# A change to a kernel

A Trainium2 kernel in raw Bass. Each change is traced through the code before it is run; then its result is given, and at the end why.

## The inputs

From the reference program:

~~~python
D_MODEL = 1024
BATCH = 1
SEQ = 256
DEPTH = 1
D_RNN = 1024
N_RNN_BLOCKS = 16
RNN_BLOCK = D_RNN // N_RNN_BLOCKS
CONV_WIDTH = 4
LRU_C = 8.0
N_HEADS = 16
N_KV_HEADS = 4
HEAD_DIM = 64
ROT_DIM = HEAD_DIM // 4
ROPE_THETA = 500000.0
N_IDX_HEADS = 8
IDX_DIM = 64
IDX_ROT_DIM = IDX_DIM // 4
TOPK_MAX = 256
Q_BLOCK = 128
D_FF = -(-8 * D_MODEL // (3 * 256)) * 256
EPS = 1e-6
IN_SPLITS = (D_RNN, D_RNN, N_HEADS * HEAD_DIM, N_KV_HEADS * HEAD_DIM, N_KV_HEADS * HEAD_DIM,
             N_IDX_HEADS * IDX_DIM, IDX_DIM, N_IDX_HEADS, D_MODEL, D_MODEL)
D_IN = sum(IN_SPLITS)
DEPTH_2 = 2
BLOCK_Q = 128
ROPE_THETA_2 = 10000.0
GRID_W = 64
D_FF_2 = 2816
N_EVEN = (DEPTH_2 + 1) // 2
N_ODD = DEPTH_2 // 2
GMLP_GROUPS = 8
GMLP_GROUP_DIM = 64
GMLP_CHUNK = 128
GMLP_WIDTH = GMLP_GROUPS * GMLP_GROUP_DIM
DIFF_HEADS = 4
DIFF_D = 64
DIFF_V = 2 * DIFF_D
MLA_HEADS = 8
MLA_Q_RANK = 256
MLA_KV_RANK = 128
MLA_NOPE = 64
MLA_ROPE = 32
MLA_V = 64
GQA_Q_HEADS = 8
GQA_KV_HEADS = 2
def setup_inputs(seed=0):
    out = dict(first_inputs(seed))
    for name, value in second_inputs(seed + 1).items():
        if name != "x":
            out[name + "_2"] = value
    return out
def setup_inputs(seed=0):
    import zlib
    import numpy as np
    out = dict(_drawn_inputs(seed))
    spreads = {}
    factors = {'rg_b_a': 8.0,
     'rg_b_x': 8.0,
     'ffn1_norm_2': 8.0,
     'ffn2_norm_2': 8.0,
     'ev_norm_2': 4.751,
     'ev_sgu_norm_2': 8.0,
     'ev_b_s_2': 8.0,
     'ev_q_norm_2': 8.0,
     'ev_k_norm_2': 8.0,
     'ev_lam_q1_2': 64.0,
     'ev_lam_k1_2': 64.0,
     'ev_lam_q2_2': 8.0,
     'ev_lam_k2_2': 6.014,
     'ev_sub_norm_2': 62.666,
     'od_norm_2': 8.0,
     'od_cq_norm_2': 29.805,
     'od_ckv_norm_2': 31.465,
     'od_mla_q_norm_2': 25.799,
     'od_mla_k_norm_2': 24.071,
     'od_gqa_q_norm_2': 31.326,
     'od_gqa_k_norm_2': 23.097}
    for name, (base, spread) in spreads.items():
        noise = np.random.default_rng([zlib.crc32(name.encode()), seed]).standard_normal(out[name].shape)
        drawn = base * np.exp(spread * noise) if base else spread * noise
        out[name] = __import__('jax').numpy.asarray(drawn.astype(out[name].dtype))
    for name, factor in factors.items():
        out[name] = (out[name] * factor).astype(out[name].dtype)
    return out
~~~

## The kernel

This version passes the check below. Parts that the changes do not touch are left out, as marked.

~~~python
from contextlib import ExitStack
import numpy as np
import concourse.bass as bass
from concourse import mybir
F32 = mybir.dt.float32
F32R = mybir.dt.float32r
I32 = mybir.dt.int32
ALU = mybir.AluOpType
ACT = mybir.ActivationFunctionType
AXX = mybir.AxisListType.X
S = 256
D = 1024
DFF = 2816
EPS = 1e-6
NRAW = 6
NHL = 6
CHUNK = 1024
MASKED = -3.0e38
TAKEN = -3.3e38
BIG = 1.0e30
COLS = {}
ROWS = {}
ROPE = {"idx": (0, 8), "full": (16, 32), "mla": (80, 16), "axial": (112, 32)}
NROPE = 176
def _tables():
    at = 0
# ... lines 27 to 32 left out
    at = 0
# ... lines 34 to 40 left out
def width(o):
    n = 1
    for d in o.shape[1:]:
        n *= d
    return n
class Estimate:
    TABLE = {ACT.Exp: "exp", ACT.Tanh: "exp", ACT.Sqrt: "sqrt", ACT.Gelu_apprx_tanh: "gelu", ACT.Silu: "silu",
             ACT.Ln: "ln"}
    def __init__(self):
        self.table = None
        self.half = False
    def activation(self, o, i, func, bias=None, scale=None, accum_out=None):
        t = 0.14 + 0.00083 * width(o) + (0.1 if accum_out is not None else 0.0)
        table = self.TABLE.get(func)
        if table is not None and table != self.table:
            self.table = table
            t += 1.28
        return t
    def tensor_tensor(self, o, a, b, op):
        return 0.12 + 0.00108 * width(o)
    def scalar_tensor_tensor(self, o, a, s, b, op0, op1, accum_out=None):
        return 0.15 + 0.00112 * width(o)
    def tensor_scalar(self, o, a, s1, s2, op0, op1=None):
        return 0.15 + 0.0006 * width(o)
    def tensor_copy(self, o, a):
        return 0.15 + 0.0011 * width(o)
    def tensor_reduce(self, o, a, axis, op):
        return 0.15 + 0.00108 * width(a)
    def reciprocal(self, o, a):
        return 0.15 + 0.0063 * width(o)
    def tensor_tensor_scan(self, o, a, b, first, op0, op1):
        return 0.15 + 0.0021 * width(o)
    def max(self, o, a):
        return 0.18 + 0.001 * width(a)
    def match_replace(self, o, m, a, v):
        return 0.25 + 0.001 * width(a)
    def memset(self, o, v):
        return 1.0
    def affine_select(self, out, in_, compare_op, fill, base, pattern, channel_multiplier):
        return 0.9
    def matmul(self, o, l, r, start=None, stop=None, skip_group_check=False):
        n = width(o)
        return self.turned(l.shape[0]) + (max(0.108, 0.00045 * n) if l.dtype == F32R else max(0.215, 0.00177 * n))
    def transpose(self, o, i, ident):
        return self.turned(i.shape[0]) + 0.109
    def turned(self, rows):
        was, self.half = self.half, rows <= 64
        return 0.09 if was != self.half else 0.0
class Queues:
    ENGINES = ("pe", "act", "dve", "pool", "sp")
    def __init__(self):
        self.q = {e: [] for e in self.ENGINES}
        self.count = {e: 0 for e in self.ENGINES}
        self.dma_count = {}
        self.at = {e: 0.0 for e in self.ENGINES}
        self.end = {}
        self.bus = 0.0
        self.estimate = Estimate()
    def when(self, *toks):
        return max([self.end.get(t, 0.0) for t in self.flat(toks)], default=0.0)
    def spend(self, eng, fn, waits):
        other = [t for t in self.flat(waits) if t[0] != eng]
        self.at[eng] = max(self.at[eng] + (0.0 if eng == "pe" else 0.02), self.when(other) + 0.1) + fn(self.estimate)
        return self.at[eng] + (0.25 if eng == "pe" else 0.08)
    @staticmethod
    def flat(waits):
        out = []
        for w in waits:
            if w is None:
                continue
            if isinstance(w, tuple) and len(w) == 2 and isinstance(w[0], str):
                out.append(w)
            else:
                out += Queues.flat(w)
        return out
    def op(self, eng, fn, *waits):
        self.count[eng] += 1
        self.q[eng].append((self.flat(waits), fn, eng, 1))
        self.end[(eng, self.count[eng])] = self.spend(eng, fn, waits)
        return (eng, self.count[eng])
    def quiet(self, eng, fn, *waits):
        self.q[eng].append((self.flat(waits), fn, None, 0))
        self.spend(eng, fn, waits)
    def dma(self, eng, sem, dst, src, *waits):
        self.dma_count[sem] = self.dma_count.get(sem, 0) + 16
        self.q[eng].append((self.flat(waits), lambda e: e.dma_start(dst, src), sem, 16))
        self.at[eng] = max(self.at[eng], self.when(waits) + 0.1) + 0.45
        self.bus = max(self.bus, self.at[eng]) + 1.5
        self.end[(sem, self.dma_count[sem])] = self.bus + 2.0
        return (sem, self.dma_count[sem])
    def now(self):
        return [(e, self.count[e]) for e in ("pe", "act", "dve", "pool") if self.count[e]]
# ... lines 133 to 146 left out
    def __init__(self, hi, lo):
        self.hi, self.lo = hi, lo
        self.ready = {}
        self.parts = {}
        self.free = None
    def block(self, k, b):
        return self.parts.get((k, b), self.ready.get(k))
def build(nc, a, out):
    with ExitStack() as ctx:
        def sb(name, shape, dt=F32, c=ctx):
            return c.enter_context(nc.sbuf_tensor(name, shape, dt))
        RW = sb("RW", [128, ROWS["n"]])
        RP = sb("RP", [128, 2, NROPE])
        CO = sb("CO", [128, COLS["n"]])
        SM = sb("SM", [128, 938])
        X = sb("X", [128, 2, D])
        AT0h = sb("AT0h", [128, 8, S], F32R)
        AT0l = sb("AT0l", [128, 8, S], F32R)
        RAW = [sb(f"RAW{i}", [128, CHUNK]) for i in range(NRAW)]
        WH = [sb(f"WH{i}", [128, CHUNK], F32R) for i in range(NHL)]
        WL = [sb(f"WL{i}", [128, CHUNK], F32R) for i in range(NHL)]
        SR = sb("SR", [128, 4, 512])
        ID = sb("ID", [128, 128])
        JK = sb("JK", [128, 2, 512], mybir.dt.bfloat16)
        with ExitStack() as c1:
            FTh = sb("FTh", [128, 22, S], F32R, c1)
            FTl = sb("FTl", [128, 22, S], F32R, c1)
            PGF = sb("PGF", [128, D], F32, c1)
        B1 = {}
        with ExitStack() as c1:
            AR = sb("AR", [128, 8, S], F32, c1)
            AG = sb("AG", [128, 8, S], F32, c1)
# ... lines 179 to 190 left out
            B1["PT"] = sb("PT1", [128, 3, 512], F32, c1)
            B1["QT"] = sb("QT1", [128, 4, 128], F32, c1)
# ... lines 193 to 204 left out
            B2["PT"] = sb("PT2", [128, 4, 512], F32, c1)
            B2["QT"] = sb("QT2", [128, 4, S], F32, c1)
# ... lines 207 to 218 left out
            B3["Q"] = sb("Q3", [128, 2, 768], F32, c1)
# ... lines 220 to 223 left out
            B3["PT"] = sb("PT3", [128, 4, 512], F32, c1)
            B3["QT"] = sb("QT3", [128, 4, S], F32, c1)
# ... lines 226 to 230 left out
        PB = [ctx.enter_context(nc.psum_tensor(f"PB{i}", [128, 512], F32)) for i in range(8)]
        names = ["pe", "act", "dve", "pool", "sp", "d_x", "d_co", "d_rw", "d_rp", "d_id", "d_bd", "d_ws",
                 "d_out", "d_x1", "d_pg"] + [f"d_w{i}" for i in range(NRAW)]
        sems = {n: ctx.enter_context(nc.semaphore("s_" + n)) for n in names}
        def col(name, t):
            i = COLS[name] + t
            return CO[:, i:i + 1]
        def row(name):
            i, n = ROWS[name]
            return RW[:, i:i + n]
        def program(plan):
            Q = Queues()
# ... lines 243 to 246 left out
            ft = Turned(FTh, FTl)
            def small(n):
                i = pos["sm"]
                pos["sm"] += n
                assert pos["sm"] <= 896
                return SM[:, i:i + n]
            banks = [(i, None) for i in range(8)]
            def take():
                i = min(range(len(banks)), key=lambda i: Q.when(banks[i][1]))
                return banks.pop(i)
            def room(n=1):
                while len(banks) < n or sorted(Q.when(t) for _, t in banks)[n - 1] > Q.at["pe"]:
                    yield sorted(Q.when(t) for _, t in banks)[n - 1] if len(banks) >= n else None
            def give(i, *toks):
                banks.append((i, toks))
            later = []
            side = []
            def run_later():
                while later:
                    later.pop(0)()
            due = {}
            def step(g):
                t = next(g)
                due[g] = 0.0 if t is None else t if isinstance(t, float) else Q.when(t)
            def pump():
                for _ in range(3):
                    for g in list(side):
                        if due.get(g, 0.0) <= Q.at["pe"]:
                            try:
                                step(g)
                            except StopIteration:
                                side.remove(g)
                    if not stage.get("fine"):
                        return
            def drain(*gens):
                while any(g in side for g in (gens or side)):
                    onward()
            def onward():
                pump()
                Q.at["pe"] = min([due[g] for g in side if due[g] > Q.at["pe"]], default=Q.at["pe"])
            def backlog():
                return max(Q.at["dve"], Q.at["act"])
            def calm(limit):
                while backlog() > Q.at["pe"] + limit:
                    yield backlog() - limit
            def crew(gens, most, limit):
                waiting, active = list(gens), []
                while waiting or active:
                    for g in list(active):
                        if due[g] <= Q.at["pe"]:
                            try:
                                step(g)
                            except StopIteration:
                                active.remove(g)
                    if waiting and len(active) < most and backlog() <= Q.at["pe"] + limit:
                        g = waiting.pop(0)
                        step(g)
                        active.append(g)
                    yield min([due[g] for g in active], default=Q.at["pe"])
            stage = {"shared": False}
            raw_free = [None] * NRAW
# ... lines 308 to 310 left out
            def load(i):
                if i < len(plan):
                    w, k0, kt, c0, n = plan[i]
                    src = a[w][k0 * 128:(k0 + kt) * 128, c0:c0 + n].rearrange("(t p) n -> p t n", p=128)
                    dst = RAW[i % NRAW][:, 0:kt * n].rearrange("p (t n) -> p t n", t=kt)
                    loaded[i] = Q.dma("sp", f"d_w{i % NRAW}", dst, src, raw_free[i % NRAW])
            highs = []
            def lower(keep):
                while len(highs) > keep:
                    i, m, th = highs.pop(0)
                    raw, hi, lo = RAW[i % NRAW], WH[i % NHL], WL[i % NHL]
                    tl = op("dve", lambda e, o=lo[:, 0:m], s=raw[:, 0:m], h=hi[:, 0:m].bitcast(F32):
                            e.tensor_tensor(o, s, h, ALU.subtract), th, loaded[i], hl_free[i % NHL])
                    raw_free[i % NRAW] = tl
                    ready[i] = (th, tl)
                    load(i + NRAW)
            def prepare(upto):
                while pos["prep"] < min(upto, len(plan)):
                    i = pos["prep"]
                    pos["prep"] += 1
                    m = plan[i][2] * plan[i][4]
                    th = op("act", lambda e, o=WH[i % NHL][:, 0:m], s=RAW[i % NRAW][:, 0:m]: e.activation(o, s, ACT.Copy),
                            loaded[i], hl_free[i % NHL])
                    highs.append((i, m, th))
            def product(w, c0, n, src, tiles, feature_major=False, part=None, carry=None, blocks=0, shift=0, each=None, hooks={}):
                kt = min(8, CHUNK // n)
                opened = part is not None and carry is None
                nb = n // 128 if feature_major else 2
# ... lines 339 to 405 left out
            def turn(dst, t0, n, src, gain, *waits, half=False):
                dst.parts.clear()
                for p in range(t0, t0 + n, 2):
# ... lines 409 to 411 left out
                    for i, t in enumerate(ts):
                        for blk in range(2):
                            o = PB[b][:, i * S + blk * 128:i * S + blk * 128 + 128]
                            tok = op("pe", lambda e, o=o, s=src(blk, t): e.transpose(o, s, ID[:, :]),
                                     waits, free, ("d_id", 16))
                    m = len(ts) * S
                    if gain is None:
# ... lines 419 to 445 left out
            def dve(fn, *waits):
                return op("dve", fn, *waits)
            def rsqrt(v, y, n, tok):
                t = small(n)
                vi, yi, ti = v.bitcast(I32), y.bitcast(I32), t.bitcast(I32)
                k = dve(lambda e: e.tensor_scalar(ti, vi, 1, None, ALU.logical_shift_right), tok)
                k = dve(lambda e: e.tensor_scalar(yi, ti, -1.0, float(0x5F3759DF), ALU.mult, ALU.add), k)
                for _ in range(3):
                    k = dve(lambda e: e.tensor_tensor(t, y, y, ALU.mult), k)
                    k = dve(lambda e: e.scalar_tensor_tensor(t, t, -0.5, v, ALU.mult, ALU.mult), k)
                    k = dve(lambda e: e.scalar_tensor_tensor(y, t, 1.5, y, ALU.add, ALU.mult), k)
                return k
            def rstd(ss, n, width, tok):
                y = small(n)
                k = dve(lambda e: e.tensor_scalar(ss, ss, 1.0 / width, EPS, ALU.mult, ALU.add), tok)
                return y, rsqrt(ss, y, n, k)
            def rope(x1, x2, h, name, t1, t2, *waits):
                at, half = ROPE[name]
                c = RP[:, :, at:at + half].unsqueeze(2).broadcast_to([128, 2, h, half])
                s = RP[:, :, at + half:at + 2 * half].unsqueeze(2).broadcast_to([128, 2, h, half])
                k1 = dve(lambda e: e.tensor_tensor(t1, x1, s, ALU.mult), *waits, ("d_rp", 16))
                k2 = dve(lambda e: e.tensor_tensor(t2, x2, s, ALU.mult), *waits)
                k3 = dve(lambda e: e.tensor_tensor(x1, x1, c, ALU.mult), k1)
                k4 = dve(lambda e: e.tensor_tensor(x2, x2, c, ALU.mult), k2)
                k5 = dve(lambda e: e.tensor_tensor(x1, x1, t2, ALU.subtract), k3)
                return dve(lambda e: e.tensor_tensor(x2, x2, t1, ALU.add), k4, k5)
            def turned_keys(dst, src, heads, d, *waits, scale=1.0):
                toks = []
                for h in range(0, heads, 2):
                    hs = range(h, min(h + 2, heads))
                    b, free = take()
                    for i, x in enumerate(hs):
                        for blk in range(2):
                            o = PB[b][0:d, i * S + blk * 128:i * S + blk * 128 + 128]
                            tok = op("pe", lambda e, o=o, s=src(blk, x): e.transpose(o, s, ID[:, :]),
                                     waits, free, ("d_id", 16))
                    o = dst[0:d, h * S:(h + len(hs)) * S]
                    tok = op("act", lambda e, o=o, s=PB[b][0:d, 0:len(hs) * S]: e.activation(o, s, ACT.Copy, scale=scale),
# ... lines 484 to 487 left out
            def stacked_keys(dst, src, places, *waits):
                toks = []
                for p in range(0, len(places), 2):
                    here = places[p:p + 2]
                    b, free = take()
                    for i in range(len(here)):
                        for blk in range(2):
                            s = src(blk, p + i)
                            o = PB[b][0:s.shape[1], i * S + blk * 128:i * S + blk * 128 + 128]
                            tok = op("pe", lambda e, o=o, s=s: e.transpose(o, s, ID[:, :]), waits, free, ("d_id", 16))
                    for j in range(2):
                        r = slice(64 * j, 64 * j + 64)
                        use = [i for i, pair in enumerate(here) if pair[j] is not None]
                        if use:
                            k0, n = here[use[0]][j], len(use)
                            k = op("act", lambda e, r=r, o=dst[r, k0:k0 + n, j, :],
                                   s=PB[b][r, use[0] * S:(use[0] + n) * S].rearrange("p (i s) -> p i s", s=S):
                                   e.activation(o, s, ACT.Copy), tok, waits)
                            toks.append(k)
                    give(b, k)
                return toks
            def attention(units, d, dv, scale, PT, QT, slots, q, kt, v, kwaits, owaits, bias=None, lam=None, many=None, chosen=None, qs=None, sums=None, late=None, rings=None, first=0):
                ns, npt, nq = len(slots), PT.shape[1], QT.shape[1]
                qt_free, s_free, pt_free, held = rings or ([None] * nq, [None] * ns, [None] * npt, set())
                done = []
                def one(n, blk, hs, nk, o_ap):
                    nb = nk // 128
                    while ("q", n % nq) in held:
                        yield
                    held.add(("q", n % nq))
                    qt = QT[0:d, n % nq, :] if d > 64 else QT[:, n % nq, 0:128]
                    sl = slots[n % ns].rearrange("p (h k) -> p h k", h=2)[:, :, 0:nk]
                    pt = PT[:, n % npt, :]
                    yield from room()
                    b, free = take()
                    if d == 64:
                        tok = op("pe", lambda e, o=PB[b][:, 0:128], s=q(blk, hs[0]): e.transpose(o, s, ID[:, :]),
                                 free, kwaits)
                        tq = op("act", lambda e, s=PB[b][:, 0:128]: e.activation(qt, s, ACT.Copy), tok,
                                qt_free[n % nq])
                    else:
                        for i, h in enumerate(hs):
                            tok = op("pe", lambda e, o=PB[b][0:d, i * 128:i * 128 + 128], s=q(blk, h):
                                     e.transpose(o, s, ID[:, :]), free, kwaits)
                        tq = op("act", lambda e, s=PB[b][0:d, 0:256]: e.activation(qt, s, ACT.Copy), tok,
                                qt_free[n % nq])
                    give(b, tq)
                    yield tq
                    yield from room()
                    b, free = take()
                    pv = PB[b][:, :].rearrange("p (h k) -> p h k", h=2)[:, :, 0:nk]
                    if d == 64:
                        tok = op("pe", lambda e, r=kt(hs[0])[:, :, 0:nk]: e.matmul(pv, qt, r, start=True, stop=True),
                                 tq, free, kwaits)
                    else:
                        for i, h in enumerate(hs):
                            tok = op("pe", lambda e, o=pv[:, i, :], i=i, r=kt(h)[0:d, 0:nk]:
                                     e.matmul(o, qt[:, i * 128:i * 128 + 128], r, start=True,
                                              stop=True), tq, free, kwaits)
                    qt_free[n % nq] = tok
                    held.remove(("q", n % nq))
# ... lines 549 to 551 left out
                    held.add(("s", n % ns))
                    mx, nm, ls, rl = small(2), small(2), small(2), small(2)
                    if bias is not None:
                        while len(chosen) <= blk:
                            yield
                        yield chosen[blk]
                        bb = bias(blk, nk).unsqueeze(1).broadcast_to([128, 2, nk])
                        k = dve(lambda e: e.scalar_tensor_tensor(sl, pv, -scale, bb, ALU.mult, ALU.subtract), tok, s_free[n % ns], kwaits, chosen[blk])
                        give(b, k)
                        k = dve(lambda e: e.tensor_reduce(nm, sl, AXX, ALU.min), k)
                        for i in range(2):
                            tx = op("act", lambda e, i=i: e.activation(
                                sl[:, i, :], sl[:, i, :], ACT.Exp, bias=nm[:, i:i + 1], scale=-1.0,
                                accum_out=ls[:, i:i + 1]), k)
                    else:
                        k = dve(lambda e: e.tensor_reduce(mx, pv, AXX, ALU.max), tok)
                        if qs is None:
                            k = dve(lambda e: e.tensor_scalar(nm, mx, -scale, None, ALU.mult), k)
                        else:
                            k = dve(lambda e: e.scalar_tensor_tensor(nm, mx, -1.0, qs(blk, hs), ALU.mult, ALU.mult), k,
                                    kwaits)
                        for i in range(2):
                            c = scale if qs is None else qs(blk, hs)[:, i:i + 1]
                            tx = op("act", lambda e, i=i, c=c: e.activation(
                                sl[:, i, :], pv[:, i, :], ACT.Exp, bias=nm[:, i:i + 1], scale=c,
                                accum_out=ls[:, i:i + 1]), k, s_free[n % ns], kwaits)
                        give(b, tx)
                    yield tx
                    k = dve(lambda e: e.reciprocal(rl, ls), tx)
                    if lam is not None:
                        k = dve(lambda e: e.tensor_scalar(rl[:, 1:2], rl[:, 1:2], lam, None, ALU.mult), k)
                        k = dve(lambda e: e.tensor_scalar(sl[:, 1, :], sl[:, 1, :], rl[:, 1:2], None,
                                                          ALU.mult), k)
# ... lines 585 to 596 left out
                    for i in maps:
                        for kb in range(nb):
                            j = (i * nb + kb) * 128
                            tok = op("pe", lambda e, o=PB[b][:, j:j + 128], s=sl[:, i, kb * 128:kb * 128 + 128]:
                                     e.transpose(o, s, ID[:, :]), free, tx, krl if lam is not None else None)
                    s_free[n % ns] = tok
                    held.remove(("s", n % ns))
                    m = len(maps) * nk
                    tp = op("act", lambda e, i=PB[b][:, 0:m]: e.activation(pt[:, 0:m], i, ACT.Copy), tok,
                            pt_free[n % npt], kwaits)
                    give(b, tp)
                    yield tp
                    while late is not None and not late:
                        yield
                    yield from room()
                    b, free = take()
                    for i in maps:
                        for kb in range(nb):
                            j = (i * nb + kb) * 128
                            tok = op("pe", lambda e, o=PB[b][:, i * dv:i * dv + dv], j=j, r=v(kb, hs[i]), kb=kb:
                                     e.matmul(o, pt[:, j:j + 128], r, start=kb == 0, stop=kb == nb - 1),
                                     tp, free, kwaits, late)
                    pt_free[n % npt] = tok
                    held.remove(("p", n % npt))
                    yield tok
                    if lam is None:
                        k = dve(lambda e: e.tensor_tensor(
                            o_ap, PB[b][:, 0:2 * dv].rearrange("p (h d) -> p h d", h=2),
                            rl.unsqueeze(2).broadcast_to([128, 2, dv]), ALU.mult), tok, krl, owaits)
                    else:
                        k = dve(lambda e: e.tensor_copy(o_ap, PB[b][:, 0:dv]), tok, owaits)
                        k = [k, op("act", lambda e: e.activation(JK[:, 0, 0:dv], PB[b][:, 0:dv], ACT.Square,
                                                                 accum_out=sums(blk, hs)), k, stage["jk"])]
# ... lines 630 to 651 left out
            def ffn(wg, g0, wu, u0, wd, factor, gain, post=None, begin={}):
# ... lines 653 to 672 left out
                    def turn_h(at=at, n=n, sl=sl, th=th, g=g):
                        turn(ft, at // 128, n // 128,
                             lambda b, t: sl[:, b, t * 128 - at:t * 128 - at + 128], None, th, stage["bar"])
                        stage[f"sr{g % 2}"] = ("pe", Q.count["pe"])
# ... lines 677 to 684 left out
                for c in range(2):
# ... lines 686 to 695 left out
                    if gain is not None:
                        later.append(lambda c=c, ks=ks: moved(c, ks, gain))
            def scaled(c, banks_, ss, kk, km, MX, g, kg):
                for b, (bank, tok) in enumerate(banks_):
                    kk.append(op("act", lambda e, bank=bank, b=b, c=c: e.activation(
                        JK[:, b, :], PB[bank][:, :], ACT.Square, accum_out=ss[:, 2 * c + b:2 * c + b + 1]),
                        tok, stage.get("jk")))
                    k = dve(lambda e, bank=bank, m=MX(b, c), g=g[:, c * 512:c * 512 + 512]:
                            e.tensor_tensor(m, PB[bank][:, :], g, ALU.mult), kk[-1], kg)
                    give(bank, k)
                    km.append(k)
                stage["jk"] = list(kk)
            def boundary(w, src, tiles, ss, kk, km, MX, gain, g, kg):
                s2 = small(4)
                xk, tq = {}, []
# ... lines 711 to 725 left out
                def squares(b):
                    for c in range(2):
                        tq.append(op("act", lambda e, c=c: e.activation(
                            JK[:, b, :], X[:, b, c * 512:c * 512 + 512], ACT.Square,
                            accum_out=s2[:, 2 * c + b:2 * c + b + 1]), xk[(b, c)], stage["jk"], tq[-1:]))
                def last(b, bank, tok):
                    if b:
                        turn_block(0, 1)
                    post(b, bank, tok)
# ... lines 735 to 755 left out
                def pre():
                    turn_block(1, 1)
                    squares(1)
                    sp_ = small(2)
                    k = dve(lambda e: e.tensor_tensor(sp_, s2[:, 0:2], s2[:, 2:4], ALU.add), tq, stage["ts0"])
                    stage["rs"], stage["rt"] = rstd(sp_, 2, D, k)
                    stage["ts0"] = list(tq)
                    stage["jk"] = list(tq)
# ... lines 764 to 767 left out
            def add_to_x(c, got_d):
                ks = []
                for b, (bank, tok) in enumerate(got_d):
                    x = X[:, b, c * 512:c * 512 + 512]
                    k = dve(lambda e, bank=bank, x=x: e.tensor_tensor(x, PB[bank][:, :], x, ALU.add),
                            tok, stage.get("jk"))
                    give(bank, k)
                    ks.append(k)
                return ks
            def gains(name, first=0):
                return lambda t: col(name, first + t)
            stage["shared"] = True
# ... lines 780 to 791 left out
            XR = XRf[:, :].rearrange("p (t s) -> p t s", t=8)
            GA = XRf[:, 0:2 * D].rearrange("p (b n) -> p b n", b=2)
            GR, XC, T = B1["GR"], B1["XC"], B1["T"]
# ... lines 795 to 806 left out
            XN = GR[:, :, :].rearrange("p t s -> p (t s)").rearrange("p (b n) -> p b n", b=2)
# ... lines 808 to 965 left out
            KT, IKT, SC = B1["KT"], B1["IKT"], B1["SC"]
            IQT = B1["PT"][:, 0, :]
            WK = BI = SC
# ... lines 969 to 972 left out
            def tmp(t, h, d):
                return t[:, 0:2 * h * d].rearrange("p (b h d) -> p b h d", b=2, h=h)
            def chooser():
# ... lines 976 to 1055 left out
                yield from chosen(1, scored[1])
            def chosen(blk, kacc):
                nk = 128 * (blk + 1)
                wk, bi = WK[:, blk, 0:nk], BI[:, blk, 0:nk]
# ... lines 1060 to 1124 left out
            def merge_gate(got_g, dst, c, past, toks):
                while len(past) < 4:
                    yield
                for b, (bank, tok) in enumerate(got_g):
                    k = op("act", lambda e, b=b, c=c, bank=bank: e.activation(
                        dst[:, b, c * 512:c * 512 + 512], PB[bank][:, :], ACT.Tanh, scale=0.5), tok, past)
                    give(bank, k)
                    toks.append(k)
# ... lines 1133 to 1140 left out
            PG = GR[:, 0:4, :].rearrange("p t s -> p (t s)")
# ... lines 1142 to 1177 left out
            TB = B2["TB"]
# ... lines 1179 to 1204 left out
            def layer0():
# ... lines 1206 to 1213 left out
                rt_ = lambda: [stage["rt"], bar]
                into, turned_, flags, kv2 = {}, {}, {}, []
                sso = small(8)
                def squared(i, got_x, dst, func=ACT.Copy):
                    ks, kq = [], []
# ... lines 1219 to 1228 left out
                    into[i] = (ks, kq)
                def roots(i, n, d):
                    ss = small(2 * n)
                    ks = [dve(lambda e, b=b: e.tensor_reduce(ss[:, n * b:n * b + n], SQ[:, i, b, :].rearrange(
                        "p (h d) -> p h d", d=d), AXX, ALU.add), into[i][1][b]) for b in range(2)]
                    return rstd(ss, 2 * n, d, ks)
                def turned_heads(i):
# ... lines 1236 to 1239 left out
                    x1, x2 = x[:, :, :, 0:32], x[:, :, :, 32:64]
                    t1 = T1[:, :, 0:256].rearrange("p b (h d) -> p b h d", d=32)
                    t2 = T2[:, :, 0:256].rearrange("p b (h d) -> p b h d", d=32)
                    tab = lambda j: TB[:, i, j].unsqueeze(2).broadcast_to([128, 2, 8, 32])
                    k1 = dve(lambda e: e.tensor_tensor(t1, x1, tab(0), ALU.mult), into[i][0], klam, bar)
                    k2 = dve(lambda e: e.tensor_tensor(t2, x2, tab(1), ALU.mult), into[i][0], klam, bar)
                    yield from calm(4.0)
                    k3 = dve(lambda e: e.tensor_tensor(x1, x1, tab(2), ALU.mult), k1)
                    k4 = dve(lambda e: e.tensor_tensor(x2, x2, tab(3), ALU.mult), k2)
                    yield from calm(4.0)
                    k5 = dve(lambda e: e.tensor_tensor(x1, x1, t2, ALU.subtract), k3)
                    k6 = dve(lambda e: e.tensor_tensor(x2, x2, t1, ALU.add), k4, k5)
                    yield from calm(4.0)
                    y, k = roots(i, 8, 64)
                    if i == 1:
                        yield from calm(4.0)
                        k = dve(lambda e: e.tensor_tensor(
                            x, x, y.rearrange("p (b h) -> p b h", b=2).unsqueeze(3).broadcast_to([128, 2, 8, 64]),
                            ALU.mult), k, k6)
                    else:
                        k = dve(lambda e: e.tensor_scalar(y, y, 64 ** -0.5, None, ALU.mult), k)
                        flags["y"] = y
                    turned_[i] = [k, k6]
                def diff():
                    while 0 not in turned_ or 1 not in turned_:
                        yield
                    yield turned_[1]
                    kk = stacked_keys(KT, lambda b, i: QK[:, b, 512 + i * 128:640 + i * 128],
                                      [(i, i) for i in range(4)], turned_[1], kz2)
                    yield turned_[0]
                    units = [(blk, (2 * h, 2 * h + 1), 256, OUT[:, blk, 512 + h * 128:512 + h * 128 + 128])
                             for blk in range(2) for h in range(4)]
                    gen, done = attention(
                        units, 64, 128, 64 ** -0.5, B2["PT"], B2["QT"], [B2["SL"][:, i, :] for i in range(6)],
                        lambda b, h: QK[:, b, h * 64:h * 64 + 128], lambda h: KT[:, h // 2],
                        lambda kb, h: V2[:, kb, (h // 2) * 128:(h // 2) * 128 + 128],
                        [kk, turned_[0], klam, bar], None, lam=lamc, many=(6, 4.0), late=kv2,
                        qs=lambda blk, hs: flags["y"][:, 8 * blk + hs[0]:8 * blk + hs[0] + 2],
                        sums=lambda blk, hs: sso[:, 4 * blk + hs[0] // 2:4 * blk + hs[0] // 2 + 1])
                    side.insert(0, gen)
                    for blk in range(2):
                        while len(done) < 4 * blk + 4 or "in" not in flags:
                            yield
                        kd = list(done[4 * blk:4 * blk + 4])
                        yield kd
                        x = OUT[:, blk, 512:1024].rearrange("p (h d) -> p h d", d=128)
                        y, k = rstd(sso[:, 4 * blk:4 * blk + 4], 4, 128, kd)
                        k = dve(lambda e, x=x, y=y: e.tensor_tensor(
                            x, x, y.unsqueeze(2).broadcast_to([128, 4, 128]), ALU.mult), k, kd)
                        yield k
                        b, free = take()
                        for h in range(4):
                            tok = op("pe", lambda e, b=b, h=h, blk=blk: e.transpose(
                                PB[b][:, h * 128:h * 128 + 128], OUT[:, blk, 512 + h * 128:512 + h * 128 + 128],
                                ID[:, :]), k, free)
                        hi, lo = (z[:, 4:8, blk * 128:blk * 128 + 128] for z in (at0.hi, at0.lo))
                        pv = PB[b][:, :].rearrange("p (h s) -> p h s", h=4)
                        th = op("act", lambda e, hi=hi, pv=pv: e.activation(hi, pv, ACT.Copy, scale=col("sub", 0)),
                                tok, at0.free, klam)
                        tl = dve(lambda e, hi=hi, lo=lo, pv=pv: e.scalar_tensor_tensor(
                            lo, pv, col("sub", 0), hi.bitcast(F32), ALU.mult, ALU.subtract), th, at0.free)
                        give(b, tl)
                        for t in range(4, 8):
                            at0.parts[(t, blk)] = (th, tl)
                    flags["out"] = True
                def gates():
# ... lines 1306 to 1308 left out
                    x = GV[:, :, :].rearrange("p b (h d) -> p b h d", d=64)
                    y, k = roots(2, 8, 64)
                    yield from calm(4.0)
                    k = dve(lambda e: e.tensor_tensor(
# ... lines 1313 to 1338 left out
                    flags["gates"] = True
                side.extend([turned_heads(1), turned_heads(0), diff()])
                squared(1, product("ev_w_in_2", 1536, 512, at0, 8), lambda b: QK[:, b, 512:1024])
                squared(0, product("ev_w_in_2", 1024, 512, at0, 8), lambda b: QK[:, b, 0:512])
                squared(2, product("ev_w_in_2", 512, 512, at0, 8), lambda b: GV[:, b, :], ACT.Gelu_apprx_tanh)
                gates_side = gates()
                side.insert(0, gates_side)
                flags["u"] = plain("ev_w_in_2", 0, 512, at0, 8, lambda b: GU[:, b, :], scale=rs_, toks=rt_,
                                   func=ACT.Gelu_apprx_tanh)
                kv2 += plain("ev_w_in_2", 2048, 512, at0, 8, lambda b: V2[:, b, :], scale=rs_, toks=rt_)
                flags["in"] = True
                drain(gates_side)
# ... lines 1351 to 1363 left out
            TG, TM = B3["TG"], B3["TM"]
            ktab3 = []
            gkq = small(1)
            def odd_tables(bar):
                for T_, name, gns, o in ((TG, "axial", ("gq", "gk"), 0), (TM, "mla", ("mq", "mk"), 64)):
                    at, half = ROPE[name]
                    c, s = RP[:, :, at:at + half], RP[:, :, at + half:at + 2 * half]
                    for i, gn in enumerate(gns):
                        g1, g2 = (row(gn)[:, j:j + half].unsqueeze(1).broadcast_to([128, 2, half])
                                  for j in (o, o + half))
                        for j, (t, g) in enumerate(((s, g1), (s, g2), (c, g1), (c, g2))):
                            ktab3.append(dve(lambda e, T_=T_, i=i, j=j, t=t, g=g: e.tensor_tensor(
                                T_[:, i, j], t, g, ALU.mult), bar, ("d_rw", 16), ("d_rp", 16)))
                            yield
                ktab3.append(dve(lambda e: e.tensor_tensor(gkq, col("mq", 0), col("mk", 0), ALU.mult), ("d_co", 16)))
            side.append(odd_tables(stage["bar"]))
            ffn("ffn1_w_gu_2b", 0, "ffn1_w_gu_2b", DFF, "ffn1_w_down_2b", 0.5, gains("od"))
            def layer1():
                bar = Q.now()
                stage["shared"] = True
                stage["fine"] = True
                rs_ = lambda: stage["rs"]
                rt_ = lambda: [stage["rt"], bar]
                OUT, CQ, G, QM, KM, V3 = (B3[x] for x in ("OUT", "CQ", "G", "Q", "K", "V"))
                KT, KG, SQ, SG = (B3[x] for x in ("KT", "KG", "SQ", "SG"))
                at3 = Turned(B3["ATh"], B3["ATl"])
                kz3 = op("pool", lambda e: e.memset(KG[:, :, :, :], 0.0), bar)
                gh = G[:, :, 0:704].rearrange("p b (h d) -> p b h d", d=64)
                qh = QM[:, :, :].rearrange("p b (h d) -> p b h d", d=96)
                kh = KM[:, :, :].rearrange("p b (h d) -> p b h d", d=96)
                rooms = [SR[:, i, :] for i in range(4)] + [B3["SL"][:, i, :] for i in range(2)]
                flags = {}
                def rotated(x1, x2, tab, h, half, *waits):
                    while "room" in flags:
                        yield
                    flags["room"] = True
                    tmp = [OUT[:, :, i * 256:i * 256 + h * half].rearrange("p b (h d) -> p b h d", h=h) for i in range(2)]
                    k1 = dve(lambda e: e.tensor_tensor(tmp[0], x1, tab(0), ALU.mult), *waits, ktab3, bar)
                    k2 = dve(lambda e: e.tensor_tensor(tmp[1], x2, tab(1), ALU.mult), *waits, ktab3, bar)
                    yield from calm(4.0)
                    k3 = dve(lambda e: e.tensor_tensor(x1, x1, tab(2), ALU.mult), k1)
# ... lines 1405 to 1409 left out
                def summed(sq, h, d, toks):
                    ss = small(2 * h)
                    s3 = ss.rearrange("p (b h) -> p b h", b=2)
                    return ss, dve(lambda e: e.tensor_reduce(s3, sq.rearrange("p b (h d) -> p b h d", d=d), AXX, ALU.add),
                                   toks)
                def over(y, h, d):
                    return y.rearrange("p (b h) -> p b h", b=2).unsqueeze(3).broadcast_to([128, 2, h, d])
# ... lines 1417 to 1448 left out
                def heads_out(gen, done, t0, c0, name):
                    side.insert(0, gen)
                    for blk in range(2):
                        while len(done) < 4 * blk + 4 or "in" not in flags:
                            yield
                        kd = list(done[4 * blk:4 * blk + 4])
                        yield kd
                        turned_out(blk, t0, c0, kd)
                    flags[name] = True
# ... lines 1458 to 1554 left out
                def evacuated(got_x, moves):
                    ks = [[] for _ in moves]
                    for b, (bank, tok) in enumerate(got_x):
                        for i, (dst, part, func, scale, toks) in enumerate(moves):
                            ks[i].append(op("act", lambda e, o=dst(b), x=part(PB[bank]), f=func, s=scale()[:, b:b + 1]:
                                            e.activation(o, x, f, scale=s), tok, toks()))
                        give(bank, ks[-1][-1])
                    return ks
# ... lines 1563 to 1618 left out
        Q, _ = program(plan)
# ... lines 1620 to 1622 left out
        def _(e):
            Q.play("sp", e, sems)
            for s, v in final[0]:
                e.wait_ge(sems[s], v)
        @block.scalar
        def _(e):
            Q.play("act", e, sems)
        @block.vector
        def _(e):
            Q.play("dve", e, sems)
        @block.gpsimd
        def _(e):
            Q.play("pool", e, sems)
        @block.tensor
        def _(e):
            Q.play("pe", e, sems)
def rope_table():
    def angles(pos, theta, half):
        inv = np.float32(theta) ** (-np.arange(half, dtype=np.float32) / np.float32(half))
        return pos.astype(np.float32)[:, None] * inv.astype(np.float32)[None, :]
    pos = np.arange(S)
    parts = []
    axial = np.concatenate([angles(pos // 64, 10000.0, 16), angles(pos % 64, 10000.0, 16)], axis=1)
    for ang in (angles(pos, 500000.0, 8), angles(pos, 10000.0, 32), angles(pos, 10000.0, 16), axial):
        parts += [np.cos(ang.astype(np.float64)), np.sin(ang.astype(np.float64))]
    t = np.concatenate(parts, axis=1).astype(np.float32)
    return np.ascontiguousarray(t.reshape(2, 128, NROPE).transpose(1, 0, 2))
def kernel(**inputs):
# ... lines 1651 to 1655 left out
    def cols(name):
        return g[name].reshape(-1, 128)
# ... lines 1658 to 1688 left out
    for n, v in arrays.items():
        v = _np.ascontiguousarray(v)
        feeds[f"in_{n}_dram"] = v
        aps[n] = nc.dram_tensor(f"in_{n}_dram", v.shape, _mybir.dt.from_np(v.dtype), kind="ExternalInput").ap()
    out = nc.dram_tensor("out_0_dram", (1, S, D), _mybir.dt.float32, kind="ExternalOutput").ap()
# ... lines 1694 to 1697 left out
~~~

## The check

Each version is built for the chip and then run in the instruction-level simulator with its race detector on. The run must end, and the outputs must be finite and agree with the reference within bounds. A version can fail by a data race, a semaphore race, a deadlock, NaN or inf, wrong values, a read of memory that it has not written, or a refusal by the build. The simulator fills memory that was never written with NaN and refuses most reads of bytes that still belong to an earlier tile.

## Change 1, to the kernel above

~~~diff
--- before.py
+++ after.py
@@ -283,7 +283,7 @@
                     onward()
             def onward():
                 pump()
-                Q.at["pe"] = min([due[g] for g in side if due[g] > Q.at["pe"]], default=Q.at["pe"])
+                Q.at["pe"] = min([due[g] for g in side if due[g] > Q.at["pe"]], default=Q.at["pe"] + 0.1)
             def backlog():
                 return max(Q.at["dve"], Q.at["act"])
             def calm(limit):
@@ -506,7 +506,7 @@
                             toks.append(k)
                     give(b, k)
                 return toks
-            def attention(units, d, dv, scale, PT, QT, slots, q, kt, v, kwaits, owaits, bias=None, lam=None, many=None, chosen=None, qs=None, sums=None, late=None, rings=None, first=0):
+            def attention(units, d, dv, scale, PT, QT, slots, q, kt, v, kwaits, owaits, bias=None, lam=None, many=None, chosen=None, qs=None, sums=None, late=None, rings=None, first=0, roots=None):
                 ns, npt, nq = len(slots), PT.shape[1], QT.shape[1]
                 qt_free, s_free, pt_free, held = rings or ([None] * nq, [None] * ns, [None] * npt, set())
                 done = []
@@ -533,6 +533,10 @@
                                 qt_free[n % nq])
                     give(b, tq)
                     yield tq
+                    while roots and not roots():
+                        yield Q.at["pe"] + 0.2
+                    if roots:
+                        yield roots()
                     yield from room()
                     b, free = take()
                     pv = PB[b][:, :].rearrange("p (h k) -> p h k", h=2)[:, :, 0:nk]
@@ -569,7 +573,7 @@
                             k = dve(lambda e: e.tensor_scalar(nm, mx, -scale, None, ALU.mult), k)
                         else:
                             k = dve(lambda e: e.scalar_tensor_tensor(nm, mx, -1.0, qs(blk, hs), ALU.mult, ALU.mult), k,
-                                    kwaits)
+                                    roots() if roots else kwaits)
                         for i in range(2):
                             c = scale if qs is None else qs(blk, hs)[:, i:i + 1]
                             tx = op("act", lambda e, i=i, c=c: e.activation(
@@ -1249,6 +1253,7 @@
                     yield from calm(4.0)
                     k5 = dve(lambda e: e.tensor_tensor(x1, x1, t2, ALU.subtract), k3)
                     k6 = dve(lambda e: e.tensor_tensor(x2, x2, t1, ALU.add), k4, k5)
+                    flags[i] = k6
                     yield from calm(4.0)
                     y, k = roots(i, 8, 64)
                     if i == 1:
@@ -1259,21 +1264,22 @@
                     else:
                         k = dve(lambda e: e.tensor_scalar(y, y, 64 ** -0.5, None, ALU.mult), k)
                         flags["y"] = y
-                    turned_[i] = [k, k6]
+                    turned_[i] = k
                 def diff():
-                    while 0 not in turned_ or 1 not in turned_:
+                    while 0 not in flags or 1 not in turned_:
                         yield
                     yield turned_[1]
                     kk = stacked_keys(KT, lambda b, i: QK[:, b, 512 + i * 128:640 + i * 128],
                                       [(i, i) for i in range(4)], turned_[1], kz2)
-                    yield turned_[0]
+                    yield flags[0]
                     units = [(blk, (2 * h, 2 * h + 1), 256, OUT[:, blk, 512 + h * 128:512 + h * 128 + 128])
                              for blk in range(2) for h in range(4)]
                     gen, done = attention(
                         units, 64, 128, 64 ** -0.5, B2["PT"], B2["QT"], [B2["SL"][:, i, :] for i in range(6)],
                         lambda b, h: QK[:, b, h * 64:h * 64 + 128], lambda h: KT[:, h // 2],
                         lambda kb, h: V2[:, kb, (h // 2) * 128:(h // 2) * 128 + 128],
-                        [kk, turned_[0], klam, bar], None, lam=lamc, many=(6, 4.0), late=kv2,
+                        [kk, flags[0], klam, bar], None, lam=lamc, many=(6, 4.0), late=kv2,
+                        roots=lambda: turned_.get(0),
                         qs=lambda blk, hs: flags["y"][:, 8 * blk + hs[0]:8 * blk + hs[0] + 2],
                         sums=lambda blk, hs: sso[:, 4 * blk + hs[0] // 2:4 * blk + hs[0] // 2 + 1])
                     side.insert(0, gen)
@@ -1384,6 +1390,8 @@
                 stage["fine"] = True
                 rs_ = lambda: stage["rs"]
                 rt_ = lambda: [stage["rt"], bar]
+                early = small(1)
+                op("act", lambda e: e.activation(early, gkq, ACT.Exp), ktab3)
                 OUT, CQ, G, QM, KM, V3 = (B3[x] for x in ("OUT", "CQ", "G", "Q", "K", "V"))
                 KT, KG, SQ, SG = (B3[x] for x in ("KT", "KG", "SQ", "SG"))
                 at3 = Turned(B3["ATh"], B3["ATl"])
~~~

### Trace

1. Hunks in order.
- `onward`: the default of the `min` becomes `Q.at["pe"] + 0.1`; this is build-time bookkeeping only.
- `attention`: new parameter `roots=None`.
- After `yield tq`: a loop until `roots()` is truthy, then `yield roots()`.
- The `scalar_tensor_tensor` that writes `nm` waits on `roots()` in place of `kwaits` when roots is given.
- `turned_heads`: `flags[i] = k6`, and `turned_[i] = k` instead of `[k, k6]`.
- `diff`: starts on `flags[0]` and `turned_[1]`; kwaits holds `flags[0]`; `roots=lambda: turned_.get(0)`.
- `layer1`: `early = small(1)`, and an ACT Exp reads `gkq` into it with wait `ktab3`.

2. `onward`. `drain` loops while a generator is in `side`. With the old default, a scan in which no `due` lay above `Q.at["pe"]` left the clock alone. The new loop yields `Q.at["pe"] + 0.2`, a float, so `step` stores it unchanged. Inside `crew` it becomes that unit's `due`. If units 4 and 5 sit at `while ("q", n % nq) in held: yield`, their due is 0.0 and the crew yields 0.0, which hides the others' 0.2. Can the clock then stand still? No: the default now adds 0.1 per round, so after two or three rounds units 0 to 3 are stepped again. `Q.at` itself never reaches the chip; the waits of the queued ops come from `flat(waits)`.

3. Can `roots()` stay falsy for ever? `turned_heads(0)` is its own entry in `side`. After `flags[0] = k6` it passes one `calm(4.0)`, whose yield `backlog() - limit` lies above the PE clock while it waits, so `onward` can advance to it. Next come `roots(0, 8, 64)`, the `tensor_scalar` on y, `flags["y"] = y` and `turned_[0] = k`, with no yield printed between. It waits for nothing held by attention. The waiting unit has already run `give(b, tq)`, so no PSUM bank is kept, only a QT slot. The loop ends.

4. Deadlock on the chip. Every token is created by `Q.op` before an op that names it, and each engine plays its list in that order. A token therefore always points backward in the trace, so no cycle can form. The new code keeps this: `roots()` returns an existing `("dve", n)`.

5. Token forms. `turned_[1]` is now a bare tuple. `Q.when(t)` flattens `(("dve", n),)`, of length 1, to the token. In `stacked_keys`, `waits` is `(("dve", n), kz2)`, of length 2, but its first member is a tuple, not a str, so `flat` recurses correctly. `flags` gains integer keys 0 and 1, which do not meet "y", "in", "out" or "gates". In layer0 the name `roots` is also a function; the keyword names attention's own parameter, and `turned_heads` still sees its own function.

6. Q operands. PE transposes of `q(blk, hs[0])` wait on kwaits, which holds `flags[0] = k6`. Columns x1 are last written by k5 and x2 by k6; k6 waits on `k4, k5`, so both halves are complete at k6. For i = 0 the later ops write y, not QK, so an early transpose reads final data. `roots` reads SQ, another buffer. For keys (i = 1), the final multiply waits on `k, k6` and writes x; `turned_[1]` is that multiply, so dropping k6 loses nothing.

7. The scale y. Its last writer is `tensor_scalar(y, y, 64 ** -0.5, ...)`, token `turned_[0]`. The Trainium skill's page on VectorE says that the DRAIN does not make a same-engine read after write safe. Is that wait kept for the `nm` op? Yes: `k, roots()` are both in its waits, where k is the reduce. The ACT Exps read y as `scale=c` with waits `k, s_free, kwaits`. This k is the `nm` op, which itself waited for roots, so y is ordered through it, for unit 0 and unit 7 alike. `nm` op loses kk, klam and bar; its direct inputs are mx, y and a constant, and its output is this unit's own `small(2)`. The preceding reduce waits on the score matmul, which waits on kwaits, so bar is still ordered before it. `c` is taken at trace time after the roots loop, so `flags["y"]` exists.

8. Other attention calls. With roots None, both `while roots` and `if roots` are skipped, and the `nm` op keeps kwaits. The `late`, PT and SL handling is untouched. The QT slot is held longer, but its release token is the same score matmul.

9. `early`. `gkq` is written by the last append in `odd_tables`, a DVE multiply of two CO columns. Does `ktab3` hold that token when layer1 begins? The generator has 16 yields and was put in `side` before the ffn; pumps in the ffn step it. The ffn and product bodies are partly left out, so the count cannot be shown. An ffn over 2816 features offers many pumps, so completion is likely, though not printed as certain.

10. Memory for `early`. `small(1)` takes a fresh column under `assert pos["sm"] <= 896`. The whole count cannot be formed, because callers are left out; growth is one column. `gkq` stays live, so a reuse of that range here is not indicated. If the column served an earlier phase, the tables' ops wait on `bar` of the ffn, and `early` waits on them. Nothing reads `early`. An SBUF [128,1] fp32 input and output are legal for ScalarE.

11. Value of the Exp. The input is `mq*mk`, and the factors are 25.799 and 24.071. If the drawn gains were near one and used bare, the product would be about 621 and exp would overflow fp32. Whether the columns hold such gains or an offset of small weights is decided in `kernel`, `_tables` and the drawn inputs, all left out. Bare gains of that size would also multiply the attention scores by about 600, making softmax nearly one-hot and the comparison fragile, which argues for the small form. This stays open as the main risk for inf.

12. Weighing. No printed wait is lost. The riskiest new access, the read of y by DVE and ACT, is closed by `k, roots() if roots else kwaits` and the ACT wait on k. What remains is an inf in the discarded `early`, then a missing `gkq` token, then the small-column assert; none follows from printed lines. The forecast is a pass.

Verdict before the run: it passes the check (chance of passing: 77 in 100).

### Result

The version produced NaN or inf.

~~~text
NonfiniteError: dt.float32@SM_set+549:[[938, 128], [1, 1]]_acted has 64 nonfinite elements, 50%
~~~

## Trying a fix

Step 11 found it. SM_set+549 with [[938, 128], [1, 1]] fits the one-column `early` in `SM`; the 64 nonfinite elements are rows where the bare Exp of `gkq` likely overflows. The table touch needs an argument whose Exp is finite.

~~~diff
--- before.py
+++ after.py
@@ -1392,5 +1392,5 @@
                 rt_ = lambda: [stage["rt"], bar]
                 early = small(1)
-                op("act", lambda e: e.activation(early, gkq, ACT.Exp), ktab3)
+                op("act", lambda e: e.activation(early, gkq, ACT.Exp, scale=1e-6), ktab3)
                 OUT, CQ, G, QM, KM, V3 = (B3[x] for x in ("OUT", "CQ", "G", "Q", "K", "V"))
                 KT, KG, SQ, SG = (B3[x] for x in ("KT", "KG", "SQ", "SG"))
~~~

The scale is applied before the function, so a `gkq` of several hundred, or even a million, gives a finite Exp. The early Exp, its wait on `ktab3` and the attention changes stay. No column, token or wait is added. A remaining risk is a fault later in `layer1` that the stop hid. Another is a nonfinite `gkq`, but only half the rows failing speaks for written, large values. A pass is expected. Chance of passing: 92 in 100.

The patched version passed the check.

The run confirms that a bounded argument ends the stop and that no later fault shows; the patched version was not run on a chip. It does not measure `gkq` or name the failing rows. The patch cures the overflow: with a scale of 1e-6 the Exp stays finite until `gkq` exceeds about 88.7 million. It adds no order and gives up no part of the change. No other printed Exp lacks a bound.

## Why change 1 failed

The check fails a version by NaN or inf, and the message shows that it applies this to what an activation writes in SBUF, a discarded value included. In fp32, exp overflows above about 88.7. Before the change no printed Exp read `gkq`, and the Exps of `attention` were held down by `bias=nm`, which takes the row's extreme off first.

No printed line reads `early`, and the patched version, which fills it with other values, passes. On a chip the inf would therefore stay in a discarded column, so only the checker objects (not run on a chip). As far as the printed lines show, the patch therefore quiets the check and changes no result that the kernel uses.

The trace in hindsight. Step 11 reached the place and the number, "the product would be about 621 and exp would overflow fp32", and then argued it away: bare gains "would also multiply the attention scores by about 600", which "argues for the small form". That plausibility argument rested on no line. The printed factors for `od_mla_q_norm_2` and `od_mla_k_norm_2` multiply the drawn gains directly, and `spreads` is empty, so nothing printed in `setup_inputs` brings them back down. The added Exp had no scale, no bias and no subtracted maximum to bound it.

Step 12 ranked the inf first among the risks, yet forecast a pass because none "follows from printed lines".

Step 9 left open whether `ktab3` already holds the `gkq` token; its count of 16 yields is right. The patched version still reads `gkq` with that same wait and passes, so no read of unwritten memory and no race was found there. Step 10's assert is met for this column, since 549 lies below 896. Step 4's "Every token is created by `Q.op`" is too wide: `Q.dma` makes tokens too, and some, such as `("d_id", 16)`, are written out. The tokens that the change adds or moves do come from `Q.op` and point backward. Steps 5 to 8 hold.

To carry over. When a change adds a throwaway Exp, for instance to bring a table in early, make sure that its argument stays below the overflow point, by a small scale or a bounded input, and do not rely on a guess about the data: the checker rejects an inf that an activation writes even in a column that nothing reads.
